# A change to a kernel

A Trainium2 kernel in Tile. Each change is traced through the code before it is run; then its result is given, and at the end why.

## The inputs

From the reference program:

~~~python
D_MODEL = 1024
BATCH = 1
SEQ = 128
DEPTH = 1
DEC_BATCH = 1
DEC_SEQ = 2048
PAST_LEN = 128
GRID_W = 64
N_MIXERS = 2
HGRN_EXPAND = 128
HGRN_HEADS = D_MODEL // HGRN_EXPAND
HGRN_DK = HGRN_EXPAND
HGRN_DV = D_MODEL // HGRN_HEADS
CHUNK = 32
N_HGRN = (DEPTH + N_MIXERS - 1) // N_MIXERS
N_CONV = DEPTH // N_MIXERS
CONV_W = 3
D_FF = 2816
N_MOD = 6
EPS = 1e-6
kernel_name = "hybrid_hgrn2_shortconv_dit_step"
_drawn_inputs = setup_inputs
def setup_inputs(seed: int = 0) -> dict:
    key = jax.random.key(seed)
    ks = jax.random.split(key, 22)
    hk = HGRN_HEADS * HGRN_DK
    hv = HGRN_HEADS * HGRN_DV
    def nrm(k, shape, scale):
        return jax.random.normal(k, shape, jnp.float32) * scale
    return {
        "x_prompt": nrm(ks[0], (BATCH, SEQ, D_MODEL), 1.0),
        "x_sample": nrm(ks[1], (DEC_BATCH, DEC_SEQ, D_MODEL), 1.0),
        "state_hgrn": nrm(ks[2], (DEC_BATCH, N_HGRN, 2, HGRN_HEADS, HGRN_DK, HGRN_DV), 0.5),
        "c": nrm(ks[3], (DEC_BATCH, D_MODEL), 1.0),
        "c_ctx": nrm(ks[4], (D_MODEL,), 1.0),
        "ada_w": nrm(ks[5], (DEPTH, D_MODEL, N_MOD * D_MODEL), 0.5 * D_MODEL ** -0.5),
        "ada_b": nrm(ks[6], (DEPTH, N_MOD * D_MODEL), 0.02),
        "norm_mix_w": 1.0 + nrm(ks[7], (DEPTH, D_MODEL), 0.05),
        "norm_ffn_w": 1.0 + nrm(ks[8], (DEPTH, D_MODEL), 0.05),
        "hgrn_w_in": nrm(ks[9], (N_HGRN, D_MODEL, 3 * hk + 2 * hv), D_MODEL ** -0.5),
        "hgrn_lower_bounds": nrm(ks[10], (2, N_HGRN + 1, hk), 0.1),
        "hgrn_gnorm_w": 1.0 + nrm(ks[11], (N_HGRN, HGRN_DV), 0.05),
        "hgrn_w_out": nrm(ks[12], (N_HGRN, hv, D_MODEL), hv ** -0.5),
        "sconv_w_in": nrm(ks[13], (N_CONV, D_MODEL, 3 * D_MODEL), D_MODEL ** -0.5),
        "sconv_conv_w": nrm(ks[14], (N_CONV, CONV_W, D_MODEL), CONV_W ** -0.5),
        "sconv_conv_b": nrm(ks[15], (N_CONV, D_MODEL), 0.01),
        "sconv_w_out": nrm(ks[16], (N_CONV, D_MODEL, D_MODEL), D_MODEL ** -0.5),
        "ffn_w_up": nrm(ks[17], (DEPTH, D_MODEL, 2 * D_FF), D_MODEL ** -0.5),
        "ffn_conv_w": nrm(ks[18], (DEPTH, CONV_W, D_FF), CONV_W ** -0.5),
        "ffn_conv_b": nrm(ks[19], (DEPTH, D_FF), 0.01),
        "ffn_w_down": nrm(ks[20], (DEPTH, D_FF, D_MODEL), D_FF ** -0.5),
        "final_norm_w": 1.0 + nrm(ks[21], (D_MODEL,), 0.05),
    }
def setup_inputs(seed=0):
    import zlib
    import numpy as np
    out = dict(_drawn_inputs(seed))
    spreads = {}
    factors = {'state_hgrn': 8.0, 'norm_ffn_w': 4.145, 'hgrn_gnorm_w': 5.545, 'ffn_conv_b': 26.512}
    for name, (base, spread) in spreads.items():
        noise = np.random.default_rng([zlib.crc32(name.encode()), seed]).standard_normal(out[name].shape)
        drawn = base * np.exp(spread * noise) if base else spread * noise
        out[name] = __import__('jax').numpy.asarray(drawn.astype(out[name].dtype))
    for name, factor in factors.items():
        out[name] = (out[name] * factor).astype(out[name].dtype)
    return out
~~~

## The kernel

This version passes the check below.

~~~python
from contextlib import ExitStack
import concourse.bass as bass
import concourse.tile as tile
from concourse import mybir
from concourse.masks import make_identity
from concourse._compat import with_exitstack
F32 = mybir.dt.float32
F16 = mybir.dt.float16
U32 = mybir.dt.uint32
AF = mybir.ActivationFunctionType
ALU = mybir.AluOpType
PSUM = bass.MemoryType.PSUM
DRAM = bass.MemoryType.DRAM
P = 128
D = 1024
KT = D // P
HEADS = 8
NLAT = 2048
NCTX = 128
NTOK = NLAT + NCTX
NCB = 22
ROW = 64
EPS = 1e-6
WS = 64.0
IWS = 1.0 / WS
PIECES = [(0, 512), (512, 512), (1024, 512), (1536, 512), (2048, 128)]
CTX = 4
PV_ADAB = 0
PV_NM = 48
PV_NF = 56
PV_FW = 64
PV_LB = 72
PV_GN = 104
PV_CW = 105
PV_CB = 171
PV_N = 193
@with_exitstack
def backbone_kernel(
    ctx: ExitStack,
    tc: tile.TileContext,
    xT: bass.AP,
    adaT: bass.AP,
    cc: bass.AP,
    pvec: bass.AP,
    w_in: bass.AP,
    w_out: bass.AP,
    w_up: bass.AP,
    w_down: bass.AP,
    state: bass.AP,
    yT: bass.AP,
    st_out: bass.AP,
):
    nc = tc.nc
    V = nc.vector
    A = nc.scalar
    T = nc.tensor
    G = nc.gpsimd
    sb = ctx.enter_context(tc.tile_pool(name="sb", bufs=1))
    ps = ctx.enter_context(tc.tile_pool(name="ps", bufs=4, space=PSUM))
    dr = ctx.enter_context(tc.tile_pool(name="dr", bufs=1, space=DRAM))
    uid = [0]
    def tl(shape, dt, tag, bufs=1):
        uid[0] += 1
        return sb.tile(shape, dt, tag=tag, name=f"{tag}_{uid[0]}", bufs=bufs)
    def pt(shape, tag, dt=F32):
        uid[0] += 1
        return ps.tile(shape, dt, tag=tag, name=f"{tag}_{uid[0]}", bufs=4)
    BUFS = {
        "q": 2, "f": 2, "k": 1, "W": 1, "V": 1, "R": 1, "qh": 1, "kh": 1,
        "qi": 1, "ks": 1, "kT": 1, "v": 2, "Am": 1, "SF": 2, "SB": 1,
        "og": 1, "o16": 1, "oT": 1, "qx": 1, "kx": 1,
        "op": 5, "qb": 5, "kvb": 5, "sg": 5,
    }
    def rt(shape, dt, tag):
        return tl(shape, dt, tag, BUFS[tag])
    EV = ["W", "V", "R", "k", "qh", "kh", "Am", "kT"]
    OD = ["q", "q", "f", "f", "v", "v", "qi", "ks"]
    LV = ["op", "qb", "kvb", "sg"]
    I32 = tl([P, P], F32, "I32")
    make_identity(nc, I32)
    I16 = tl([P, P], F16, "I16")
    V.tensor_copy(I16, I32)
    ones = tl([P, P], F32, "ones")
    G.memset(ones, 1.0)
    mh = tl([P, 4], F32, "mh")
    G.memset(mh, -0.5)
    m32 = tl([P, 512], F32, "m32")
    G.memset(m32, 0.0)
    G.memset(m32.rearrange("p (b c) -> p b c", c=32)[:, :, 0:1], 1.0)
    mk = tl([P, 2, 64], F32, "mk")
    G.memset(mk, 1.0)
    for hf in range(2):
        sl = slice(64 * hf, 64 * hf + 64)
        G.affine_select(out=mk[sl, 0], in_=mk[sl, 0], compare_op=ALU.is_ge, fill=0.0,
                        base=0, pattern=[[1, 64]], channel_multiplier=-1)
        G.affine_select(out=mk[sl, 1], in_=mk[sl, 1], compare_op=ALU.is_ge, fill=0.0,
                        base=0, pattern=[[-1, 64]], channel_multiplier=1)
    mku = mk.bitcast(U32)
    sel = []
    for i in range(1):
        t = tl([P, 2, 4, 64], F32, f"sel{i}")
        G.memset(t, 0.0)
        sel.append(t)
    pv = tl([P, PV_N], F32, "pv")
    nc.sync.dma_start(pv, pvec)
    cs = tl([P, 2, D], F32, "cs")
    for s in range(2):
        nc.sync.dma_start(cs[:, s], cc[s : s + 1, :].partition_broadcast(P))
    lbx = tl([P, 2, 2, 8], F32, "lbx")
    lbv = pv[:, PV_LB : PV_LB + 32].rearrange("p (d i h) -> p d i h", d=2, i=2)
    lbm = tl([P, 2, 8], F32, "lbm")
    V.tensor_tensor(lbm, lbv[:, :, 0], lbv[:, :, 1], ALU.max)
    for i in range(2):
        V.tensor_tensor(lbx[:, :, i], lbv[:, :, i], lbm, ALU.subtract)
    A.activation(lbx, lbx, AF.Exp)
    V.tensor_tensor(lbm, lbx[:, :, 0], lbx[:, :, 1], ALU.add)
    V.reciprocal(lbm, lbm)
    V.tensor_tensor(lbm, lbm, lbx[:, :, 0], ALU.mult)
    c0 = tl([P, 2, 8], F32, "c0")
    c1 = tl([P, 2, 8], F32, "c1")
    c1n = tl([P, 2, 8], F32, "c1n")
    V.tensor_scalar(c0, lbm, 0.5, 0.5, ALU.mult, ALU.add)
    V.tensor_scalar(c1, lbm, -0.5, 0.5, ALU.mult, ALU.add)
    V.tensor_scalar(c1n, lbm, 0.5, -0.5, ALU.mult, ALU.add)
    A.activation(cs, cs, AF.Silu)
    gw64 = tl([P, 1], F32, "gw64")
    V.tensor_scalar_mul(gw64, pv[:, PV_GN : PV_GN + 1], WS)
    cws = tl([P, 66], F32, "cws")
    V.tensor_scalar_mul(cws, pv[:, PV_CW : PV_CW + 66], IWS)
    mod = tl([P, 48, 2], F32, "mod")
    def ada(j0, j1):
        for j in range(j0, j1):
            raw = tl([P, D], F32, "wr", 2)
            nc.sync.dma_start(raw, adaT[j * P : (j + 1) * P, :])
            for s in range(2):
                junk = rt([P, D], F16, "og")
                V.scalar_tensor_tensor(junk, raw, 1.0, cs[:, s], ALU.mult, ALU.mult,
                                       accum_out=mod[:, j, s : s + 1])
        V.tensor_tensor(
            mod[:, j0:j1], mod[:, j0:j1],
            pv[:, PV_ADAB + j0 : PV_ADAB + j1].unsqueeze(2).to_broadcast([P, j1 - j0, 2]),
            ALU.add)
    wmod = tl([P, 2, 8, 2], F32, "wmod")
    def norm_scale(i, col, chunk):
        V.scalar_tensor_tensor(
            wmod[:, i], mod[:, 8 * chunk : 8 * chunk + 8], 1.0,
            pv[:, col : col + 8].unsqueeze(2).to_broadcast([P, 8, 2]), ALU.add, ALU.mult)
    def rstd_bc(sq_acc, n):
        nb = n // P
        pss = pt([P, 4], "sc")
        for j in range(nb):
            T.matmul(pss[:, j : j + 1], sq_acc[:, j * P : (j + 1) * P], ones[:, 0:1],
                     start=True, stop=True)
        r = tl([P, 4], F32, "rs", 2)
        V.tensor_scalar(r[:, :nb], pss[:, :nb], 1.0 / D, EPS, ALU.mult, ALU.add)
        r2 = tl([P, 4], F32, "rs2", 2)
        G.tensor_tensor(r2[:, :nb], r[:, :nb], mh[:, :nb], ALU.pow)
        bc = pt([P, 512], "sc")
        for j in range(nb):
            dg = tl([P, P], F32, "dg", 2)
            V.tensor_scalar_mul(dg, I32, r2[:, j : j + 1])
            T.matmul(bc[:, j * P : (j + 1) * P], ones, dg, start=True, stop=True)
        return bc
    def sumsq(xs, n, tags):
        acc = rt([P, 512], F32, tags[2])
        A.activation(acc[:, :n], xs[0][:, :n], AF.Square)
        for k in range(1, KT):
            sq = rt([P, 512], F32, tags[k % 2])
            A.activation(sq[:, :n], xs[k][:, :n], AF.Square)
            V.tensor_tensor(acc[:, :n], acc[:, :n], sq[:, :n], ALU.add)
        return acc
    def modulated(xs, bc, n, i, chunk, s, alloc, ttag):
        hs = []
        for k in range(KT):
            t = rt([P, 512], F32, ttag)
            V.scalar_tensor_tensor(t[:, :n], xs[k][:, :n], wmod[:, i, k, s : s + 1],
                                   bc[:, :n], ALU.mult, ALU.mult)
            h = alloc(k)
            sh = mod[:, 8 * chunk + k, s : s + 1]
            A.activation(h[:, 0, :], t[:, :n], AF.Identity, bias=sh)
            V.scalar_tensor_tensor(h[:, 1, :], t[:, :n], sh, h[:, 0, :], ALU.add, ALU.subtract)
            hs.append(h)
        return hs
    def load_w(src, dsthi, dstlo, scale=WS):
        raw = tl([P, D], F32, "wr", 2)
        nc.sync.dma_start(raw, src)
        r3 = raw.rearrange("p (k c) -> p k c", c=P)
        if isinstance(scale, float):
            A.activation(dsthi, r3, AF.Copy, scale=scale)
        else:
            A.activation(dsthi, r3, AF.Identity, scale=scale)
        V.scalar_tensor_tensor(dstlo, r3, scale, dsthi, ALU.mult, ALU.subtract)
    def mm3(out, whl, hhl, n, first, last):
        T.matmul(out, whl[0], hhl[:, 0, :n], start=first, stop=False)
        T.matmul(out, whl[0], hhl[:, 1, :n], start=False, stop=False)
        T.matmul(out, whl[1], hhl[:, 0, :n], start=False, stop=last)
    H = {}
    ada(0, 8)
    ada(8, 16)
    norm_scale(0, PV_NM, 1)
    for p, (t0, n) in enumerate(PIECES):
        tags = EV if p % 2 == 0 else OD
        xs = []
        for k in range(KT):
            x = rt([P, 512], F32, tags[k])
            nc.sync.dma_start(x[:, :n], xT[k * P : (k + 1) * P, t0 : t0 + n])
            xs.append(x)
        acc = sumsq(xs, n, ["op", "qb", "kvb"])
        bc = rstd_bc(acc, n)
        def alloc(k, n=n):
            if n == 512:
                return tl([P, 2, 512], F16, "H", 32)
            return tl([P, 2, n], F16, "Hc", 8)
        H[p] = modulated(xs, bc, n, 0, 0, int(p == CTX), alloc, "sg")
    def blk(t, n):
        return t[:, :n].rearrange("p (b h c) -> p b h c", h=2, c=32)
    def half(t, n):
        return t[:, :n].rearrange("p (b h c) -> p b h c", h=2, c=64)
    def qtr(t, n):
        return t[:, :n].rearrange("p (b h g c) -> p b h g c", h=2, g=2, c=32)
    def direction(hd, p, n, d, qt, ft):
        nb = n // P
        a = d
        b = 1 - d
        kt_ = rt([P, 512], F32, "k")
        V.tensor_scalar(kt_[:, :n], ft[:, :n], c1n[:, d, hd : hd + 1], c1[:, d, hd : hd + 1],
                        ALU.mult, ALU.add)
        V.tensor_scalar(ft[:, :n], ft[:, :n], c1[:, d, hd : hd + 1], c0[:, d, hd : hd + 1],
                        ALU.mult, ALU.add)
        W = rt([P, 512], F32, "W")
        Vs = rt([P, 512], F32, "V")
        if d == 0:
            V.tensor_tensor_scan(W[:, :n], m32[:, :n], ft[:, :n], 1.0, ALU.max, ALU.mult)
            G.memset(Vs[:, n - 1 : n], 1.0)
            V.tensor_tensor_scan(Vs[:, : n - 1][:, ::-1], ft[:, 1:n][:, ::-1],
                                 m32[:, 1:n], 1.0, ALU.mult, ALU.max)
            last = 31
        else:
            V.tensor_tensor_scan(W[:, :n][:, ::-1], m32[:, :n], ft[:, :n][:, ::-1], 1.0,
                                 ALU.max, ALU.mult)
            G.memset(Vs[:, 0:1], 1.0)
            V.tensor_tensor_scan(Vs[:, 1:n], ft[:, : n - 1], m32[:, 1:n], 1.0,
                                 ALU.mult, ALU.max)
            last = 0
        R = rt([P, 512], F32, "R")
        V.reciprocal(blk(R, n)[:, :, a], blk(Vs, n)[:, :, a])
        V.reciprocal(blk(R, n)[:, :, b], blk(W, n)[:, :, b])
        qh = rt([P, 512], F32, "qh")
        kh = rt([P, 512], F32, "kh")
        V.tensor_tensor(blk(qh, n)[:, :, a], blk(qt, n)[:, :, a], blk(R, n)[:, :, a], ALU.mult)
        V.tensor_tensor(blk(qh, n)[:, :, b], blk(qt, n)[:, :, b], blk(W, n)[:, :, b], ALU.mult)
        V.tensor_tensor(blk(kh, n)[:, :, a], blk(kt_, n)[:, :, a], blk(Vs, n)[:, :, a], ALU.mult)
        V.tensor_tensor(blk(kh, n)[:, :, b], blk(kt_, n)[:, :, b], blk(R, n)[:, :, b], ALU.mult)
        Dh = tl([P, 4, 2, 1], F32, "Dh", 2)
        D128 = tl([P, 4, 1], F32, f"D128{d}", 2 if d == 0 else 6)
        W5 = qtr(W, n)
        V.tensor_tensor(Dh[:, :nb], W5[:, :, :, 0, last : last + 1],
                        W5[:, :, :, 1, last : last + 1], ALU.mult)
        V.tensor_tensor(D128[:, :nb], Dh[:, :nb, 0], Dh[:, :nb, 1], ALU.mult)
        qi = rt([P, 512], F32, "qi" if d == 0 else ("qb" if n == 512 else "qi"))
        ks = rt([P, 512], F32, "ks")
        qx = rt([P, 4, 64], F32, "qx")
        kx = rt([P, 4, 64], F32, "kx")
        ha, hb = a, b
        q5, k5, V5 = qtr(qt, n), qtr(kt_, n), qtr(Vs, n)
        qh5, kh5 = qtr(qh, n), qtr(kh, n)
        qi5, ks5 = qtr(qi, n), qtr(ks, n)
        qx4 = qx[:, :nb].rearrange("p b (g c) -> p b g c", g=2)
        kx4 = kx[:, :nb].rearrange("p b (g c) -> p b g c", g=2)
        def dbc(h, g):
            return W5[:, :, h, g, last : last + 1].to_broadcast([P, nb, 32])
        for h, dst in ((ha, qi5[:, :, ha]), (hb, qx4)):
            V.tensor_tensor(dst[:, :, a], q5[:, :, h, a], W5[:, :, h, a], ALU.mult)
            V.tensor_tensor(dst[:, :, b], qh5[:, :, h, b], dbc(h, a), ALU.mult)
        for h, dst in ((hb, ks5[:, :, hb]), (ha, kx4)):
            V.tensor_tensor(dst[:, :, b], k5[:, :, h, b], V5[:, :, h, b], ALU.mult)
            V.tensor_tensor(dst[:, :, a], kh5[:, :, h, a], dbc(h, b), ALU.mult)
        V.tensor_tensor(half(qi, n)[:, :, hb], qx[:, :nb],
                        Dh[:, :nb, ha].to_broadcast([P, nb, 64]), ALU.mult)
        V.tensor_tensor(half(ks, n)[:, :, ha], kx[:, :nb],
                        Dh[:, :nb, hb].to_broadcast([P, nb, 64]), ALU.mult)
        return qh, kh, qx, kx, qi, ks, D128
    spill = {}
    selc = [0]
    def forward(hd, p, wq, wvg, SF):
        t0, n = PIECES[p]
        nb = n // P
        hp = H[p]
        qt = rt([P, 512], F32, "q")
        fts = []
        for i in range(3):
            pj = pt([P, 512], "pj")
            for k in range(KT):
                mm3(pj[:, :n], (wq[i][:, 0, k], wq[i][:, 1, k]), hp[k], n, k == 0, k == KT - 1)
            if i == 0:
                A.activation(qt[:, :n], pj[:, :n], AF.Silu, scale=IWS)
            else:
                ft = rt([P, 512], F32, "f")
                A.activation(ft[:, :n], pj[:, :n], AF.Tanh, scale=0.5 * IWS)
                fts.append(ft)
        vt = rt([P, 512], F32, "v")
        if n == 512:
            sg = rt([P, 512], F32, "sg")
        else:
            sg = tl([P, n], F32, "sgc", 1)
        for j0 in range(0, nb, 2):
            m = min(2, nb - j0)
            pj = pt([P, 2, 2, P], "pj")
            for jj in range(m):
                tok = slice((j0 + jj) * P, (j0 + jj + 1) * P)
                o = pj[:, :, jj, :]
                for k in range(KT):
                    T.matmul(o, hp[k][:, 0, tok], wvg[:, 0, k], start=(k == 0), stop=False)
                    T.matmul(o, hp[k][:, 0, tok], wvg[:, 1, k], start=False, stop=False)
                    T.matmul(o, hp[k][:, 1, tok], wvg[:, 0, k], start=False, stop=(k == KT - 1))
            A.activation(vt[:, j0 * P : (j0 + m) * P].rearrange("p (b c) -> p b c", c=P),
                         pj[:, 0, :m], AF.Copy, scale=IWS)
            A.activation(sg[:, j0 * P : (j0 + m) * P].rearrange("p (b c) -> p b c", c=P),
                         pj[:, 1, :m], AF.Silu, scale=IWS)
        se = sel[0]
        selc[0] += 1
        tfb = pt([P, 2, 4, 64], "sc")
        toff = pt([P, 4, 64], "sc")
        dd = []
        for d in range(2):
            r = direction(hd, p, n, d, qt, fts[d])
            dd.append(r)
            qh, kh, qx, kx, qi, ks, D128 = r
            for j in range(nb):
                for hf in range(2):
                    c = slice(j * P + 64 * hf, j * P + 64 * hf + 64)
                    T.matmul(tfb[64 * hf : 64 * hf + 64, d, j], kh[:, c], qh[:, c],
                             start=True, stop=True)
            for j in range(nb):
                T.matmul(toff[64 * d : 64 * d + 64, j], kx[:, j], qx[:, j], start=True, stop=True)
        V.copy_predicated(se[:, :, :nb], mku.unsqueeze(2).to_broadcast([P, 2, nb, 64]),
                          tfb[:, :, :nb])
        Am = rt([P, 4, 2, 64], F32, "Am")
        for hf in range(2):
            sl = slice(64 * hf, 64 * hf + 64)
            V.tensor_tensor(Am[sl, :nb, hf], se[sl, 0, :nb], se[sl, 1, :nb], ALU.add)
            A.activation(Am[sl, :nb, 1 - hf], toff[sl, :nb], AF.Copy)
        if n == 512:
            op = rt([P, 512], F32, "op")
            kvb = rt([P, 512], F32, "kvb")
        else:
            op = tl([P, n], F32, "opc", 1)
            kvb = None
        for d in range(2):
            ks, D128 = dd[d][5], dd[d][6]
            pk = pt([P, 512], "sc")
            for j in range(nb):
                T.transpose(pk[:, j * P : (j + 1) * P], ks[:, j * P : (j + 1) * P], I32)
            kT = rt([P, 512], F32, "kT")
            A.activation(kT[:, :n], pk[:, :n], AF.Copy)
            pkv = pt([P, 512], "sc")
            for j in range(nb):
                c = slice(j * P, (j + 1) * P)
                T.matmul(pkv[:, c], kT[:, c], vt[:, c], start=True, stop=True)
            if p == CTX:
                so = tl([P, P], F32, "so", 1)
                A.activation(so, pkv[:, :P], AF.Copy)
                nc.sync.dma_start(st_out[d, hd], so)
            elif d == 1:
                A.activation(kvb, pkv, AF.Copy)
            else:
                Snext = rt([P, 4, P], F32, "SF")
                for j in range(nb):
                    dst = SF[:, j + 1] if j + 1 < nb else Snext[:, 0]
                    if j + 1 < nb or p < CTX - 1:
                        V.scalar_tensor_tensor(dst, SF[:, j], D128[:, j], pkv[:, j * P : (j + 1) * P],
                                               ALU.mult, ALU.add)
        po = pt([P, 512], "sc")
        for j in range(nb):
            c = slice(j * P, (j + 1) * P)
            T.matmul(po[:, c], Am[:, j].rearrange("p h c -> p (h c)"), vt[:, c],
                     start=True, stop=(p == CTX))
            if p != CTX:
                T.matmul(po[:, c], dd[0][4][:, c], SF[:, j], start=False, stop=True)
        A.activation(op[:, :n], po[:, :n], AF.Copy)
        live = (op, kvb, sg, dd[1][4], dd[1][6])
        return live, (Snext if p != CTX else None)
    def finish(hd, p, op, sg):
        t0, n = PIECES[p]
        nb = n // P
        ss = tl([P, 4], F32, "ss", 2)
        for j in range(nb):
            jk = tl([P, P], F32, "jk", 1)
            A.activation(jk, op[:, j * P : (j + 1) * P], AF.Square, accum_out=ss[:, j : j + 1])
        r = tl([P, 4], F32, "rs", 2)
        V.tensor_scalar(r[:, :nb], ss[:, :nb], 1.0 / P, EPS, ALU.mult, ALU.add)
        r2 = tl([P, 4], F32, "rs2", 2)
        G.tensor_tensor(r2[:, :nb], r[:, :nb], mh[:, :nb], ALU.pow)
        og = rt([P, 512], F32, "og")
        for j in range(nb):
            c = slice(j * P, (j + 1) * P)
            V.scalar_tensor_tensor(og[:, c], op[:, c], r2[:, j : j + 1], sg[:, c],
                                   ALU.mult, ALU.mult)
        o16 = rt([P, 2, 512], F16, "o16")
        A.activation(o16[:, 0, :n], og[:, :n], AF.Copy)
        V.tensor_tensor(o16[:, 1, :n], og[:, :n], o16[:, 0, :n], ALU.subtract)
        pT = pt([P, 2, 512], "sc", F16)
        for i in range(2):
            for j in range(nb):
                c = slice(j * P, (j + 1) * P)
                T.transpose(pT[:, i, c], o16[:, i, c], I16)
        oT = rt([P, 2, 512], F16, "oT")
        A.activation(oT[:, :, :n], pT[:, :, :n], AF.Copy)
        sp = dr.tile([P, 2, n], F16, tag=f"sp{hd}_{p}", name=f"sp{hd}_{p}")
        nc.sync.dma_start(sp, oT[:, :, :n])
        spill[hd, p] = sp
    def backward(hd, lives):
        SB = rt([P, 4, P], F32, "SB")
        nc.sync.dma_start(SB[:, 3], state[1, hd])
        for p in range(CTX - 1, -1, -1):
            op, kvb, sg, qb, D128 = lives[p]
            po = pt([P, 512], "sc")
            SBn = rt([P, 4, P], F32, "SB") if p > 0 else None
            for j in range(3, -1, -1):
                c = slice(j * P, (j + 1) * P)
                T.matmul(po[:, c], qb[:, c], SB[:, j], start=True, stop=True)
                dst = SB[:, j - 1] if j > 0 else (SBn[:, 3] if p > 0 else None)
                if dst is not None:
                    V.scalar_tensor_tensor(dst, SB[:, j], D128[:, j], kvb[:, c],
                                           ALU.mult, ALU.add)
            V.tensor_tensor(op, po, op, ALU.add)
            finish(hd, p, op, sg)
            SB = SBn
    BUFS["SB"] = 2
    for hd in range(HEADS):
        wq = []
        for i in range(3):
            w = tl([P, 2, KT, P], F16, "wp", 4)
            load_w(w_in[hd, i], w[:, 0], w[:, 1])
            wq.append(w)
        wvg = tl([P, 2, KT, 2 * P], F16, "wvg", 1)
        for i in range(2):
            load_w(w_in[hd, 3 + i], wvg[:, 0, :, i * P : (i + 1) * P],
                   wvg[:, 1, :, i * P : (i + 1) * P])
        SF = rt([P, 4, P], F32, "SF")
        nc.sync.dma_start(SF[:, 0], state[0, hd])
        lives = {}
        for p in range(len(PIECES)):
            lives[p], SF = forward(hd, p, wq, wvg, SF)
        backward(hd, lives)
        finish(hd, CTX, lives[CTX][0], lives[CTX][2])
        if hd < 4:
            ada(16 + 8 * hd, 24 + 8 * hd)
    norm_scale(1, PV_NF, 4)
    g64 = tl([P, 2, 8, 2], F32, "g64")
    for i, chunk in enumerate((2, 5)):
        V.tensor_scalar_mul(g64[:, i], mod[:, 8 * chunk : 8 * chunk + 8], IWS)
    wo = []
    for i in range(4):
        w = tl([P, 2, KT, P], F16, "wp", 4)
        wo.append(w)
    for i, tg in enumerate(("wvg", "cs")):
        w2 = tl([P, 2, 2, KT, P], F16, tg, 1)
        wo += [w2[:, 0], w2[:, 1]]
    for m in range(KT):
        load_w(w_out[m], wo[m][:, 0], wo[m][:, 1], gw64)
    X = {}
    H2 = {}
    hc = []
    for p, (t0, n) in enumerate(PIECES):
        s = int(p == CTX)
        tags = EV if p % 2 == 0 else OD
        ogs = []
        if p == CTX:
            ogc = tl([P, HEADS, 2, n], F16, "wr", 2)
        for k in range(HEADS):
            t = rt([P, 2, 512], F16, tags[k]) if p != CTX else ogc[:, k]
            nc.sync.dma_start(t[:, :, :n], spill[k, p])
            ogs.append(t)
        xs = []
        for m in range(KT):
            x = tl([P, 512], F32, "H", 32) if n == 512 else tl([P, n], F32, "Hc", 8)
            nc.sync.dma_start(x, xT[m * P : (m + 1) * P, t0 : t0 + n])
            xs.append(x)
            pj = pt([P, 512], "pj")
            for k in range(HEADS):
                mm3(pj[:, :n], (wo[m][:, 0, k], wo[m][:, 1, k]), ogs[k], n, k == 0, k == KT - 1)
            V.scalar_tensor_tensor(x, pj[:, :n], g64[:, 0, m, s : s + 1], x, ALU.mult, ALU.add)
        X[p] = xs
        acc = sumsq(xs, n, ["og", "o16", "oT"])
        bc = rstd_bc(acc, n)
        def alloc(k, p=p, n=n):
            if p < 2:
                return rt([P, 2, 512], F16, LV[(8 * p + k) % 4])
            if p < CTX:
                return rt([P, 2, 512], F16, (EV if p == 2 else OD)[k])
            if k == 0:
                hc.append(tl([P, KT, 2, n], F16, "cs", 1))
            return hc[0][:, k]
        H2[p] = modulated(xs, bc, n, 1, 3, s, alloc, "SB")
    def final_norm(p):
        t0, n = PIECES[p]
        acc = sumsq(X[p], n, ["op", "qb", "kvb"])
        bc = rstd_bc(acc, n)
        for m in range(KT):
            y = rt([P, 512], F32, "SB")
            V.scalar_tensor_tensor(y[:, :n], X[p][m], pv[:, PV_FW + m : PV_FW + m + 1],
                                   bc[:, :n], ALU.mult, ALU.mult)
            nc.sync.dma_start(yT[m * P : (m + 1) * P, t0 : t0 + n], y[:, :n])
    for cb in range(NCB):
        if cb % 2 == 0:
            w2 = tl([P, 2, 2, KT, P], F16, "wvg", 1)
            wa, wg = w2[:, 0], w2[:, 1]
        else:
            wa = tl([P, 2, KT, P], F16, "wp", 4)
            wg = tl([P, 2, KT, P], F16, "wp", 4)
        load_w(w_up[cb, 0], wa[:, 0], wa[:, 1])
        load_w(w_up[cb, 1], wg[:, 0], wg[:, 1])
        wd = tl([P, 2, KT, P], F16, "wp", 4)
        load_w(w_down[cb], wd[:, 0], wd[:, 1])
        w0 = cws[:, cb : cb + 1]
        w1 = cws[:, 22 + cb : 23 + cb]
        w2_ = cws[:, 44 + cb : 45 + cb]
        cbias = pv[:, PV_CB + cb : PV_CB + cb + 1]
        for p, (t0, n) in enumerate(PIECES):
            s = int(p == CTX)
            hp = H2[p]
            pa = pt([P, 512], "pj")
            pg = pt([P, 512], "pj")
            for pp, w in ((pa, wa), (pg, wg)):
                for k in range(KT):
                    mm3(pp[:, :n], (w[:, 0, k], w[:, 1, k]), hp[k], n, k == 0, k == KT - 1)
            y = rt([P, 512], F32, "SF")
            A.activation(y[:, :n], pa[:, :n], AF.Identity, bias=cbias, scale=w1)
            row = ROW if n == 512 else n
            y3 = y[:, :n].rearrange("p (r c) -> p r c", c=row)
            a3 = pa[:, :n].rearrange("p (r c) -> p r c", c=row)
            V.scalar_tensor_tensor(y3[:, :, 1:], a3[:, :, : row - 1], w0, y3[:, :, 1:],
                                   ALU.mult, ALU.add)
            V.scalar_tensor_tensor(y3[:, :, : row - 1], a3[:, :, 1:], w2_, y3[:, :, : row - 1],
                                   ALU.mult, ALU.add)
            A.activation(y[:, :n], y[:, :n], AF.Silu)
            V.scalar_tensor_tensor(y[:, :n], pg[:, :n], IWS, y[:, :n], ALU.mult, ALU.mult)
            u = rt([P, 2, 512], F16, "o16" if (cb + p) % 2 else "oT")
            A.activation(u[:, 0, :n], y[:, :n], AF.Copy)
            V.tensor_tensor(u[:, 1, :n], y[:, :n], u[:, 0, :n], ALU.subtract)
            for m in range(KT):
                pd = pt([P, 512], "sc")
                mm3(pd[:, :n], (wd[:, 0, m], wd[:, 1, m]), u, n, True, True)
                x = X[p][m]
                V.scalar_tensor_tensor(x, pd[:, :n], g64[:, 1, m, s : s + 1], x,
                                       ALU.mult, ALU.add)
            if cb == NCB - 1:
                final_norm(p)
def kernel(**inputs):
    import numpy as np
    import concourse.bacc as bacc
    from concourse.bass_utils import run_bass_kernel_spmd as run
    g = {k: np.asarray(v) for k, v in inputs.items()}
    f = np.ascontiguousarray
    def cols(a):
        return a.reshape(-1, P).T
    xT = f(np.concatenate([g["x_sample"][0], g["x_prompt"][0]], axis=0).T)
    adaT = f(g["ada_w"][0].T)
    cc = f(np.concatenate([g["c"], g["c_ctx"][None]], axis=0))
    pvec = f(np.concatenate(
        [cols(g["ada_b"][0]), cols(g["norm_mix_w"][0]), cols(g["norm_ffn_w"][0]),
         cols(g["final_norm_w"]), cols(g["hgrn_lower_bounds"]), cols(g["hgrn_gnorm_w"][0]),
         cols(g["ffn_conv_w"][0]), cols(g["ffn_conv_b"][0])], axis=1))
    w_in = f(g["hgrn_w_in"][0].reshape(KT, P, 5, HEADS, P).transpose(3, 2, 1, 0, 4)
             .reshape(HEADS, 5, P, D))
    w_out = f(g["hgrn_w_out"][0].reshape(HEADS, P, KT, P).transpose(2, 1, 0, 3).reshape(KT, P, D))
    w_up = f(g["ffn_w_up"][0].reshape(KT, P, 2, NCB, P).transpose(3, 2, 1, 0, 4)
             .reshape(NCB, 2, P, D))
    w_down = f(g["ffn_w_down"][0].reshape(NCB, P, D))
    state = f(g["state_hgrn"][0, 0])
    arrays = {"xT": xT, "adaT": adaT, "cc": cc, "pvec": pvec, "w_in": w_in, "w_out": w_out,
              "w_up": w_up, "w_down": w_down, "state": state}
    outs = {"yT": (D, NTOK), "st_out": (2, HEADS, P, P)}
    nc = bacc.Bacc("TRN2", target_bir_lowering=False, num_devices=1)
    args = {k: nc.dram_tensor(k, a.shape, mybir.dt.from_np(a.dtype), kind="ExternalInput").ap()
            for k, a in arrays.items()}
    for k, shape in outs.items():
        args[k] = nc.dram_tensor(k, shape, F32, kind="ExternalOutput").ap()
    with tile.TileContext(nc) as tc:
        backbone_kernel(tc, **args)
    r = run(nc, [arrays], core_ids=[0]).results[0]
    y = r["yT"].T
    return f(y[None, NLAT:]), f(y[None, :NLAT]), r["st_out"][None, None]
~~~

## The check

Each version is built for the chip and then run in the instruction-level simulator with its race detector on. The run must end, and the outputs must be finite and agree with the reference within bounds. A version can fail by a data race, a semaphore race, a deadlock, NaN or inf, wrong values, a read of memory that it has not written, or a refusal by the build. The simulator fills memory that was never written with NaN and refuses most reads of bytes that still belong to an earlier tile. Tile gives a tile its slot at its first write; tiles of one tag take their slots in the order in which the code first writes them, while other ready work may be reordered; a deadlock over slots is found when the kernel is built.

## Change 1, to the kernel above

~~~diff
--- before.py
+++ after.py
@@ -33,12 +33,14 @@
 PV_GN = 104
 PV_CW = 105
 PV_CB = 171
-PV_N = 193
+PV_C = 193
+PV_N = 209
 @with_exitstack
 def backbone_kernel(
     ctx: ExitStack,
     tc: tile.TileContext,
     xT: bass.AP,
+    ada01: bass.AP,
     adaT: bass.AP,
     cc: bass.AP,
     pvec: bass.AP,
@@ -67,9 +69,10 @@
         return ps.tile(shape, dt, tag=tag, name=f"{tag}_{uid[0]}", bufs=4)
     BUFS = {
         "q": 2, "f": 2, "k": 1, "W": 1, "V": 1, "R": 1, "qh": 1, "kh": 1,
-        "qi": 1, "ks": 1, "kT": 1, "v": 2, "Am": 1, "SF": 2, "SB": 1,
+        "qi": 1, "ks": 1, "kT": 1, "v": 2, "Am": 1, "SF": 2, "SB": 2,
         "og": 1, "o16": 1, "oT": 1, "qx": 1, "kx": 1,
-        "op": 5, "qb": 5, "kvb": 5, "sg": 5,
+        "op": 5, "qb": 4, "kvb": 4, "sg": 5,
+        "wp": 8, "wr": 2, "ar": 1,
     }
     def rt(shape, dt, tag):
         return tl(shape, dt, tag, BUFS[tag])
@@ -103,9 +106,7 @@
         sel.append(t)
     pv = tl([P, PV_N], F32, "pv")
     nc.sync.dma_start(pv, pvec)
-    cs = tl([P, 2, D], F32, "cs")
-    for s in range(2):
-        nc.sync.dma_start(cs[:, s], cc[s : s + 1, :].partition_broadcast(P))
+    cst = tl([P, 2, KT], F32, "cst")
     lbx = tl([P, 2, 2, 8], F32, "lbx")
     lbv = pv[:, PV_LB : PV_LB + 32].rearrange("p (d i h) -> p d i h", d=2, i=2)
     lbm = tl([P, 2, 8], F32, "lbm")
@@ -122,57 +123,87 @@
     V.tensor_scalar(c0, lbm, 0.5, 0.5, ALU.mult, ALU.add)
     V.tensor_scalar(c1, lbm, -0.5, 0.5, ALU.mult, ALU.add)
     V.tensor_scalar(c1n, lbm, 0.5, -0.5, ALU.mult, ALU.add)
-    A.activation(cs, cs, AF.Silu)
+    A.activation(cst, pv[:, PV_C : PV_C + 16].rearrange("p (s k) -> p s k", s=2), AF.Silu)
     gw64 = tl([P, 1], F32, "gw64")
     V.tensor_scalar_mul(gw64, pv[:, PV_GN : PV_GN + 1], WS)
     cws = tl([P, 66], F32, "cws")
     V.tensor_scalar_mul(cws, pv[:, PV_CW : PV_CW + 66], IWS)
     mod = tl([P, 48, 2], F32, "mod")
-    def ada(j0, j1):
-        for j in range(j0, j1):
-            raw = tl([P, D], F32, "wr", 2)
-            nc.sync.dma_start(raw, adaT[j * P : (j + 1) * P, :])
-            for s in range(2):
-                junk = rt([P, D], F16, "og")
-                V.scalar_tensor_tensor(junk, raw, 1.0, cs[:, s], ALU.mult, ALU.mult,
-                                       accum_out=mod[:, j, s : s + 1])
+    def ada_add(j0, j1, acc):
         V.tensor_tensor(
-            mod[:, j0:j1], mod[:, j0:j1],
+            mod[:, j0:j1], acc,
             pv[:, PV_ADAB + j0 : PV_ADAB + j1].unsqueeze(2).to_broadcast([P, j1 - j0, 2]),
             ALU.add)
+    def ada_first(chunk):
+        pr = [pt([2, 512], "pj") for _ in range(2)]
+        for k in range(KT):
+            raw = rt([P, D], F32, "wp")
+            nc.sync.dma_start(raw, ada01[chunk, k])
+            for i in range(2):
+                T.matmul(pr[i], cst[:, :, k], raw[:, i * 512 : (i + 1) * 512],
+                         start=(k == 0), stop=(k == KT - 1))
+        row = rt([2, D], F32, "wr")
+        for i in range(2):
+            A.activation(row[:, i * 512 : (i + 1) * 512], pr[i], AF.Copy)
+        pc = pt([P, KT, 2], "sc")
+        for k in range(KT):
+            T.transpose(pc[:, k], row[:, k * P : (k + 1) * P], I32[:2, :2])
+        ada_add(8 * chunk, 8 * chunk + 8, pc)
+    def ada_one(j):
+        raw = rt([P, D], F32, "ar")
+        nc.sync.dma_start(raw, adaT[(j - 16) * P : (j - 15) * P, :])
+        for s in range(2):
+            junk = rt([P, D], F16, "og")
+            V.scalar_tensor_tensor(junk, raw, 1.0, cs[s], ALU.mult, ALU.mult,
+                                   accum_out=mod[:, j, s : s + 1])
     wmod = tl([P, 2, 8, 2], F32, "wmod")
     def norm_scale(i, col, chunk):
         V.scalar_tensor_tensor(
             wmod[:, i], mod[:, 8 * chunk : 8 * chunk + 8], 1.0,
             pv[:, col : col + 8].unsqueeze(2).to_broadcast([P, 8, 2]), ALU.add, ALU.mult)
-    def rstd_bc(sq_acc, n):
+    def rstd_bc(pss, n):
         nb = n // P
-        pss = pt([P, 4], "sc")
-        for j in range(nb):
-            T.matmul(pss[:, j : j + 1], sq_acc[:, j * P : (j + 1) * P], ones[:, 0:1],
-                     start=True, stop=True)
         r = tl([P, 4], F32, "rs", 2)
         V.tensor_scalar(r[:, :nb], pss[:, :nb], 1.0 / D, EPS, ALU.mult, ALU.add)
         r2 = tl([P, 4], F32, "rs2", 2)
         G.tensor_tensor(r2[:, :nb], r[:, :nb], mh[:, :nb], ALU.pow)
         bc = pt([P, 512], "sc")
         for j in range(nb):
-            dg = tl([P, P], F32, "dg", 2)
+            dg = tl([P, P], F32, "dg", 1)
             V.tensor_scalar_mul(dg, I32, r2[:, j : j + 1])
             T.matmul(bc[:, j * P : (j + 1) * P], ones, dg, start=True, stop=True)
         return bc
-    def sumsq(xs, n, tags):
+    def sumsq_pe(xs, n, tags):
+        nb = n // P
+        pr = pt([1, 512], "pj")
+        for k in range(KT):
+            sq = rt([P, 512], F32, tags[k % len(tags)])
+            A.activation(sq[:, :n], xs[k][:, :n], AF.Square)
+            T.matmul(pr[:, :n], ones[:, 0:1], sq[:, :n], start=(k == 0), stop=(k == KT - 1))
+        row = rt([1, 512], F32, "og")
+        A.activation(row[:, :n], pr[:, :n], AF.Copy)
+        pss = pt([P, 4], "sc")
+        for j in range(nb):
+            T.matmul(pss[:, j : j + 1], row[:, j * P : (j + 1) * P], ones[0:1, 0:1],
+                     start=True, stop=True)
+        return pss
+    def sumsq(xs, n, tags, eng):
+        nb = n // P
         acc = rt([P, 512], F32, tags[2])
         A.activation(acc[:, :n], xs[0][:, :n], AF.Square)
         for k in range(1, KT):
             sq = rt([P, 512], F32, tags[k % 2])
             A.activation(sq[:, :n], xs[k][:, :n], AF.Square)
-            V.tensor_tensor(acc[:, :n], acc[:, :n], sq[:, :n], ALU.add)
-        return acc
+            eng.tensor_tensor(acc[:, :n], acc[:, :n], sq[:, :n], ALU.add)
+        pss = pt([P, 4], "sc")
+        for j in range(nb):
+            T.matmul(pss[:, j : j + 1], acc[:, j * P : (j + 1) * P], ones[:, 0:1],
+                     start=True, stop=True)
+        return pss
     def modulated(xs, bc, n, i, chunk, s, alloc, ttag):
         hs = []
         for k in range(KT):
-            t = rt([P, 512], F32, ttag)
+            t = rt([P, 512], F32, ttag[k % len(ttag)])
             V.scalar_tensor_tensor(t[:, :n], xs[k][:, :n], wmod[:, i, k, s : s + 1],
                                    bc[:, :n], ALU.mult, ALU.mult)
             h = alloc(k)
@@ -182,7 +213,7 @@
             hs.append(h)
         return hs
     def load_w(src, dsthi, dstlo, scale=WS):
-        raw = tl([P, D], F32, "wr", 2)
+        raw = rt([P, D], F32, "wr")
         nc.sync.dma_start(raw, src)
         r3 = raw.rearrange("p (k c) -> p k c", c=P)
         if isinstance(scale, float):
@@ -195,23 +226,36 @@
         T.matmul(out, whl[0], hhl[:, 1, :n], start=False, stop=False)
         T.matmul(out, whl[1], hhl[:, 0, :n], start=False, stop=last)
     H = {}
-    ada(0, 8)
-    ada(8, 16)
-    norm_scale(0, PV_NM, 1)
-    for p, (t0, n) in enumerate(PIECES):
-        tags = EV if p % 2 == 0 else OD
-        xs = []
+    XS = {}
+    def load_x(p):
+        t0, n = PIECES[p]
+        XS[p] = []
         for k in range(KT):
-            x = rt([P, 512], F32, tags[k])
+            x = rt([P, 512], F32, {0: EV, 1: OD, CTX: EV}[p][k] if p in (0, 1, CTX) else LV[k % 4])
             nc.sync.dma_start(x[:, :n], xT[k * P : (k + 1) * P, t0 : t0 + n])
-            xs.append(x)
-        acc = sumsq(xs, n, ["op", "qb", "kvb"])
-        bc = rstd_bc(acc, n)
-        def alloc(k, n=n):
+            XS[p].append(x)
+    def norm1(p, pss):
+        n = PIECES[p][1]
+        bc = rstd_bc(pss, n)
+        def alloc(k):
             if n == 512:
                 return tl([P, 2, 512], F16, "H", 32)
             return tl([P, 2, n], F16, "Hc", 8)
-        H[p] = modulated(xs, bc, n, 0, 0, int(p == CTX), alloc, "sg")
+        H[p] = modulated(XS[p], bc, n, 0, 0, int(p == CTX), alloc, ["SB"])
+    SQ = ["o16", "oT", "SF", "SF"]
+    load_x(0)
+    ps0 = sumsq_pe(XS[0], 512, SQ)
+    ada_first(1)
+    ada_first(0)
+    norm_scale(0, PV_NM, 1)
+    load_x(1)
+    norm1(0, ps0)
+    cs = []
+    for s in range(2):
+        t = rt([P, D], F32, "wp")
+        nc.sync.dma_start(t, cc[s : s + 1, :].partition_broadcast(P))
+        A.activation(t, t, AF.Silu)
+        cs.append(t)
     def blk(t, n):
         return t[:, :n].rearrange("p (b h c) -> p b h c", h=2, c=32)
     def half(t, n):
@@ -310,9 +354,9 @@
                 tok = slice((j0 + jj) * P, (j0 + jj + 1) * P)
                 o = pj[:, :, jj, :]
                 for k in range(KT):
-                    T.matmul(o, hp[k][:, 0, tok], wvg[:, 0, k], start=(k == 0), stop=False)
-                    T.matmul(o, hp[k][:, 0, tok], wvg[:, 1, k], start=False, stop=False)
-                    T.matmul(o, hp[k][:, 1, tok], wvg[:, 0, k], start=False, stop=(k == KT - 1))
+                    T.matmul(o, hp[k][:, 0, tok], wvg[0][:, k], start=(k == 0), stop=False)
+                    T.matmul(o, hp[k][:, 0, tok], wvg[1][:, k], start=False, stop=False)
+                    T.matmul(o, hp[k][:, 1, tok], wvg[0][:, k], start=False, stop=(k == KT - 1))
             A.activation(vt[:, j0 * P : (j0 + m) * P].rearrange("p (b c) -> p b c", c=P),
                          pj[:, 0, :m], AF.Copy, scale=IWS)
             A.activation(sg[:, j0 * P : (j0 + m) * P].rearrange("p (b c) -> p b c", c=P),
@@ -426,126 +470,159 @@
             V.tensor_tensor(op, po, op, ALU.add)
             finish(hd, p, op, sg)
             SB = SBn
-    BUFS["SB"] = 2
     for hd in range(HEADS):
         wq = []
         for i in range(3):
-            w = tl([P, 2, KT, P], F16, "wp", 4)
+            w = rt([P, 2, KT, P], F16, "wp")
             load_w(w_in[hd, i], w[:, 0], w[:, 1])
             wq.append(w)
-        wvg = tl([P, 2, KT, 2 * P], F16, "wvg", 1)
+        wvg = [rt([P, KT, 2 * P], F16, "wp") for _ in range(2)]
         for i in range(2):
-            load_w(w_in[hd, 3 + i], wvg[:, 0, :, i * P : (i + 1) * P],
-                   wvg[:, 1, :, i * P : (i + 1) * P])
+            load_w(w_in[hd, 3 + i], wvg[0][:, :, i * P : (i + 1) * P],
+                   wvg[1][:, :, i * P : (i + 1) * P])
         SF = rt([P, 4, P], F32, "SF")
         nc.sync.dma_start(SF[:, 0], state[0, hd])
         lives = {}
         for p in range(len(PIECES)):
             lives[p], SF = forward(hd, p, wq, wvg, SF)
+            if hd == 0 and p < CTX:
+                if p > 0:
+                    load_x(p + 1)
+                norm1(p + 1, sumsq(XS[p + 1], PIECES[p + 1][1], ["o16", "oT", "og"], V))
+            j = 16 + 5 * (hd - 1) + p
+            if hd > 0 and j < 48:
+                ada_one(j)
         backward(hd, lives)
         finish(hd, CTX, lives[CTX][0], lives[CTX][2])
-        if hd < 4:
-            ada(16 + 8 * hd, 24 + 8 * hd)
+    ada_add(16, 48, mod[:, 16:48])
     norm_scale(1, PV_NF, 4)
     g64 = tl([P, 2, 8, 2], F32, "g64")
     for i, chunk in enumerate((2, 5)):
         V.tensor_scalar_mul(g64[:, i], mod[:, 8 * chunk : 8 * chunk + 8], IWS)
     wo = []
-    for i in range(4):
-        w = tl([P, 2, KT, P], F16, "wp", 4)
+    for m in range(KT):
+        w = rt([P, 2, KT, P], F16, "wp")
+        load_w(w_out[m], w[:, 0], w[:, 1], gw64)
         wo.append(w)
-    for i, tg in enumerate(("wvg", "cs")):
-        w2 = tl([P, 2, 2, KT, P], F16, tg, 1)
-        wo += [w2[:, 0], w2[:, 1]]
-    for m in range(KT):
-        load_w(w_out[m], wo[m][:, 0], wo[m][:, 1], gw64)
     X = {}
     H2 = {}
+    OG = {}
     hc = []
-    for p, (t0, n) in enumerate(PIECES):
-        s = int(p == CTX)
-        tags = EV if p % 2 == 0 else OD
-        ogs = []
-        if p == CTX:
-            ogc = tl([P, HEADS, 2, n], F16, "wr", 2)
-        for k in range(HEADS):
-            t = rt([P, 2, 512], F16, tags[k]) if p != CTX else ogc[:, k]
-            nc.sync.dma_start(t[:, :, :n], spill[k, p])
-            ogs.append(t)
-        xs = []
+    def load_og(p, heads, tags):
+        n = PIECES[p][1]
+        for k in heads:
+            if p == CTX:
+                if k == 0:
+                    OG[p, -1] = rt([P, HEADS, 2, n], F16, "wr")
+                t = OG[p, -1][:, k]
+            elif tags is None:
+                t = tl([P, 2, 512], F16, "H", 32)
+            else:
+                t = rt([P, 2, 512], F16, tags[k])
+            nc.sync.dma_start(t, spill[k, p])
+            OG[p, k] = t
+    def load_res(p):
+        t0, n = PIECES[p]
+        X[p] = []
         for m in range(KT):
             x = tl([P, 512], F32, "H", 32) if n == 512 else tl([P, n], F32, "Hc", 8)
             nc.sync.dma_start(x, xT[m * P : (m + 1) * P, t0 : t0 + n])
-            xs.append(x)
+            X[p].append(x)
+    def project(p, heads):
+        n = PIECES[p][1]
+        s = int(p == CTX)
+        for m in range(KT):
             pj = pt([P, 512], "pj")
-            for k in range(HEADS):
-                mm3(pj[:, :n], (wo[m][:, 0, k], wo[m][:, 1, k]), ogs[k], n, k == 0, k == KT - 1)
+            for k in heads:
+                mm3(pj[:, :n], (wo[m][:, 0, k], wo[m][:, 1, k]), OG[p, k], n,
+                    k == heads[0], k == heads[-1])
+            x = X[p][m]
             V.scalar_tensor_tensor(x, pj[:, :n], g64[:, 0, m, s : s + 1], x, ALU.mult, ALU.add)
-        X[p] = xs
-        acc = sumsq(xs, n, ["og", "o16", "oT"])
-        bc = rstd_bc(acc, n)
+    EARLY = list(range(HEADS - 1))
+    LATE = [HEADS - 1]
+    for p in (0, 1):
+        load_og(p, EARLY, None)
+        load_res(p)
+        project(p, EARLY)
+    for p, (t0, n) in enumerate(PIECES):
+        s = int(p == CTX)
+        if p < 2:
+            load_og(p, LATE, EV if p == 0 else OD)
+            project(p, LATE)
+        else:
+            load_og(p, EARLY + LATE, EV if p == 2 else OD)
+            load_res(p)
+            project(p, EARLY + LATE)
+        bc = rstd_bc(sumsq(X[p], n, ["og", "o16", "oT"], G), n)
         def alloc(k, p=p, n=n):
             if p < 2:
-                return rt([P, 2, 512], F16, LV[(8 * p + k) % 4])
+                return rt([P, 2, 512], F16, LV[k % 4])
             if p < CTX:
                 return rt([P, 2, 512], F16, (EV if p == 2 else OD)[k])
             if k == 0:
-                hc.append(tl([P, KT, 2, n], F16, "cs", 1))
+                hc.append(rt([P, KT, 2, n], F16, "ar"))
             return hc[0][:, k]
-        H2[p] = modulated(xs, bc, n, 1, 3, s, alloc, "SB")
+        H2[p] = modulated(X[p], bc, n, 1, 3, s, alloc, ["SB"])
     def final_norm(p):
         t0, n = PIECES[p]
-        acc = sumsq(X[p], n, ["op", "qb", "kvb"])
-        bc = rstd_bc(acc, n)
+        bc = rstd_bc(sumsq(X[p], n, ["op", "qb", "kvb"], G), n)
         for m in range(KT):
-            y = rt([P, 512], F32, "SB")
+            y = rt([P, 512], F32, LV[m % 4])
             V.scalar_tensor_tensor(y[:, :n], X[p][m], pv[:, PV_FW + m : PV_FW + m + 1],
                                    bc[:, :n], ALU.mult, ALU.mult)
             nc.sync.dma_start(yT[m * P : (m + 1) * P, t0 : t0 + n], y[:, :n])
-    for cb in range(NCB):
-        if cb % 2 == 0:
-            w2 = tl([P, 2, 2, KT, P], F16, "wvg", 1)
-            wa, wg = w2[:, 0], w2[:, 1]
-        else:
-            wa = tl([P, 2, KT, P], F16, "wp", 4)
-            wg = tl([P, 2, KT, P], F16, "wp", 4)
-        load_w(w_up[cb, 0], wa[:, 0], wa[:, 1])
-        load_w(w_up[cb, 1], wg[:, 0], wg[:, 1])
-        wd = tl([P, 2, KT, P], F16, "wp", 4)
-        load_w(w_down[cb], wd[:, 0], wd[:, 1])
+    def up(cb, p, wa, wg, utag):
+        n = PIECES[p][1]
+        hp = H2[p]
         w0 = cws[:, cb : cb + 1]
         w1 = cws[:, 22 + cb : 23 + cb]
-        w2_ = cws[:, 44 + cb : 45 + cb]
+        w2 = cws[:, 44 + cb : 45 + cb]
         cbias = pv[:, PV_CB + cb : PV_CB + cb + 1]
+        pa = pt([P, 512], "pj")
+        pg = pt([P, 512], "pj")
+        for pp, w in ((pa, wa), (pg, wg)):
+            for k in range(KT):
+                mm3(pp[:, :n], (w[:, 0, k], w[:, 1, k]), hp[k], n, k == 0, k == KT - 1)
+        y = rt([P, 512], F32, "SF")
+        A.activation(y[:, :n], pa[:, :n], AF.Identity, bias=cbias, scale=w1)
+        row = ROW if n == 512 else n
+        y3 = y[:, :n].rearrange("p (r c) -> p r c", c=row)
+        a3 = pa[:, :n].rearrange("p (r c) -> p r c", c=row)
+        V.scalar_tensor_tensor(y3[:, :, 1:], a3[:, :, : row - 1], w0, y3[:, :, 1:],
+                               ALU.mult, ALU.add)
+        V.scalar_tensor_tensor(y3[:, :, : row - 1], a3[:, :, 1:], w2, y3[:, :, : row - 1],
+                               ALU.mult, ALU.add)
+        A.activation(y[:, :n], y[:, :n], AF.Silu)
+        V.scalar_tensor_tensor(y[:, :n], pg[:, :n], IWS, y[:, :n], ALU.mult, ALU.mult)
+        u = rt([P, 2, 512], F16, utag)
+        A.activation(u[:, 0, :n], y[:, :n], AF.Copy)
+        V.tensor_tensor(u[:, 1, :n], y[:, :n], u[:, 0, :n], ALU.subtract)
+        return u
+    for c2 in range(0, NCB, 2):
+        ws = []
+        for cb in (c2, c2 + 1):
+            wa = rt([P, 2, KT, P], F16, "wp")
+            load_w(w_up[cb, 0], wa[:, 0], wa[:, 1])
+            wg = rt([P, 2, KT, P], F16, "wp")
+            load_w(w_up[cb, 1], wg[:, 0], wg[:, 1])
+            ws.append((wa, wg))
+        wd = []
+        for cb in (c2, c2 + 1):
+            w = rt([P, 2, KT, P], F16, "wp")
+            load_w(w_down[cb], w[:, 0], w[:, 1])
+            wd.append(w)
         for p, (t0, n) in enumerate(PIECES):
             s = int(p == CTX)
-            hp = H2[p]
-            pa = pt([P, 512], "pj")
-            pg = pt([P, 512], "pj")
-            for pp, w in ((pa, wa), (pg, wg)):
-                for k in range(KT):
-                    mm3(pp[:, :n], (w[:, 0, k], w[:, 1, k]), hp[k], n, k == 0, k == KT - 1)
-            y = rt([P, 512], F32, "SF")
-            A.activation(y[:, :n], pa[:, :n], AF.Identity, bias=cbias, scale=w1)
-            row = ROW if n == 512 else n
-            y3 = y[:, :n].rearrange("p (r c) -> p r c", c=row)
-            a3 = pa[:, :n].rearrange("p (r c) -> p r c", c=row)
-            V.scalar_tensor_tensor(y3[:, :, 1:], a3[:, :, : row - 1], w0, y3[:, :, 1:],
-                                   ALU.mult, ALU.add)
-            V.scalar_tensor_tensor(y3[:, :, : row - 1], a3[:, :, 1:], w2_, y3[:, :, : row - 1],
-                                   ALU.mult, ALU.add)
-            A.activation(y[:, :n], y[:, :n], AF.Silu)
-            V.scalar_tensor_tensor(y[:, :n], pg[:, :n], IWS, y[:, :n], ALU.mult, ALU.mult)
-            u = rt([P, 2, 512], F16, "o16" if (cb + p) % 2 else "oT")
-            A.activation(u[:, 0, :n], y[:, :n], AF.Copy)
-            V.tensor_tensor(u[:, 1, :n], y[:, :n], u[:, 0, :n], ALU.subtract)
+            us = [up(c2 + i, p, ws[i][0], ws[i][1], (("o16", "oT"), ("SB", "SB"))[i][p % 2])
+                  for i in range(2)]
             for m in range(KT):
                 pd = pt([P, 512], "sc")
-                mm3(pd[:, :n], (wd[:, 0, m], wd[:, 1, m]), u, n, True, True)
+                for i in range(2):
+                    mm3(pd[:, :n], (wd[i][:, 0, m], wd[i][:, 1, m]), us[i], n, i == 0, i == 1)
                 x = X[p][m]
                 V.scalar_tensor_tensor(x, pd[:, :n], g64[:, 1, m, s : s + 1], x,
                                        ALU.mult, ALU.add)
-            if cb == NCB - 1:
+            if c2 == NCB - 2:
                 final_norm(p)
 def kernel(**inputs):
     import numpy as np
@@ -556,12 +633,13 @@
     def cols(a):
         return a.reshape(-1, P).T
     xT = f(np.concatenate([g["x_sample"][0], g["x_prompt"][0]], axis=0).T)
-    adaT = f(g["ada_w"][0].T)
+    ada01 = f(g["ada_w"][0][:, : 2 * D].reshape(KT, P, 2, D).transpose(2, 0, 1, 3))
+    adaT = f(g["ada_w"][0][:, 2 * D :].T)
     cc = f(np.concatenate([g["c"], g["c_ctx"][None]], axis=0))
     pvec = f(np.concatenate(
         [cols(g["ada_b"][0]), cols(g["norm_mix_w"][0]), cols(g["norm_ffn_w"][0]),
          cols(g["final_norm_w"]), cols(g["hgrn_lower_bounds"]), cols(g["hgrn_gnorm_w"][0]),
-         cols(g["ffn_conv_w"][0]), cols(g["ffn_conv_b"][0])], axis=1))
+         cols(g["ffn_conv_w"][0]), cols(g["ffn_conv_b"][0]), cols(cc)], axis=1))
     w_in = f(g["hgrn_w_in"][0].reshape(KT, P, 5, HEADS, P).transpose(3, 2, 1, 0, 4)
              .reshape(HEADS, 5, P, D))
     w_out = f(g["hgrn_w_out"][0].reshape(HEADS, P, KT, P).transpose(2, 1, 0, 3).reshape(KT, P, D))
@@ -569,7 +647,7 @@
              .reshape(NCB, 2, P, D))
     w_down = f(g["ffn_w_down"][0].reshape(NCB, P, D))
     state = f(g["state_hgrn"][0, 0])
-    arrays = {"xT": xT, "adaT": adaT, "cc": cc, "pvec": pvec, "w_in": w_in, "w_out": w_out,
+    arrays = {"xT": xT, "ada01": ada01, "adaT": adaT, "cc": cc, "pvec": pvec, "w_in": w_in, "w_out": w_out,
               "w_up": w_up, "w_down": w_down, "state": state}
     outs = {"yT": (D, NTOK), "st_out": (2, HEADS, P, P)}
     nc = bacc.Bacc("TRN2", target_bir_lowering=False, num_devices=1)
~~~

### Trace

1. Inventory in diff order.
 - `PV_N` grows to 209; `ada01` is a new input.
 - `BUFS`: "SB" is 2 from the start, "qb" and "kvb" drop from 5 to 4, and "wp" 8, "wr" 2, "ar" 1 are added.
 - The old `cs` tile goes; `cst` [P,2,8] is read from `pv`.
 - `ada` splits into `ada_add`, `ada_first` (PE, tags "wp", "wr", "pj", "sc") and `ada_one` ("ar", "og").
 - `rstd_bc` takes sums already in PSUM; `sumsq_pe` and `sumsq` allocate `pss` under "sc"; "dg" drops to 1.
 - `modulated` takes a tag list; `load_w` uses `rt`.
 - The norm prologue becomes `load_x`/`norm1`, with pieces 1 to 4 normalised inside head 0's loop; `cs` becomes two "wp" tiles.
 - `wvg` becomes two "wp" tiles.
 - The output projection splits into EARLY and LATE heads, with early `og` tiles under "H".
 - The FFN runs column blocks in pairs, with `u` also under "SB".
 - The host adds `ada01`, a shortened `adaT` and `cols(cc)`.

2. Host layout. `cols(cc)` reshapes (2,1024) to 16 columns, column s*8+k, which agrees with `"p (s k) -> p s k"`. 193+16=209 matches `PV_N`. `ada01[chunk,k]` is [128,1024], rows being input features, matching the contraction with `cst[:, :, k]`. `adaT` row (j-16)*128 runs to row 31*128 at j=47, the last block of 4096 rows. These indices agree.

3. `ada_first`. Does the accumulation mix groups? `pr[0]` and `pr[1]` are separate PSUM tiles, each a whole bank [2,512], and each starts at k=0 and stops at k=7. The row transposes are [2,128] with `I32[:2,:2]`, output [128,2], fp32; nothing accumulates in `pc`. `ada_add` takes one PSUM tensor and one SBUF tensor, inside the single-PSUM-input limit that the Trainium skill's PSUM page gives for VectorE. GpSimd's new `eng.tensor_tensor` works on `acc` and `sq`, both SBUF. All legal.

4. Space. Old "wp" 4*4096, "wvg" 8192 and "cs" 8192 make 32768 bytes; new "wp" is 8*4096=32768 and "ar" adds 4096. "qb" and "kvb" return 2*2048, "dg" returns 512, and `pv` and `cst` add 128. The sum does not grow.

5. "wp" slots. The 16 raw tiles of `ada_first` come and go; the two `cs` tiles stay until `ada_one(47)`, at hd=7, p=1 (16+30+1). Each head takes 5 of the remaining 6, and the next head's second tile waits for the previous head's weights to be released after its last forward. The 8 `wo` tiles need all 8 slots after `cs` is finished. A pair of FFN blocks needs 6. This order can advance.

6. Prologue order. `load_x(0)` takes EV. `sumsq_pe(XS[0], 512, SQ)` and the two `ada_first` calls follow. Then `load_x(1)` takes OD = `["q", "q", "f", "f", "v", "v", "qi", "ks"]`. Since `"q": 2, "f": 2`, `"v": 2`, `"qi": 1, "ks": 1`, the eight x tiles of piece 1 occupy every slot of those five tags. `norm1(0, ps0)` reads only `XS[0]`, so EV is released there, and OD is not.

7. Head 0, p=0. The loop calls `lives[p], SF = forward(hd, p, wq, wvg, SF)` first. Its `qt = rt([P, 512], F32, "q")` is the third tile of "q"; the two slots hold `XS[1][0]` and `XS[1][1]`. Its first write, the Silu activation, needs `XS[1][0]` released. Question: who reads `XS[1]` last? `norm1(1, ...)`, through `modulated`'s `V.scalar_tensor_tensor(t[:, :n], xs[k][:, :n], wmod..., bc[:, :n], ...)`. That call stands after `forward(0, 0)` in the code: `norm1(p + 1, sumsq(XS[p + 1], ...))`.

8. Can `norm1(1)` be hoisted ahead, as independent ready work? Its data need only `XS[1]`, `wmod`, `mod` and constants. The squares use "o16", "oT", "og", which `forward` does not touch, so those may run early. Next comes `pss = pt([P, 4], "sc")`, then `bc = pt([P, 512], "sc")`. Tiles of one tag get slots in code order. `forward(0, 0)` writes "sc" tiles before these: `tfb`, `toff`, then two each of `pk` and `pkv`, then `po`, seven in all. So `pss` for piece 1 cannot receive a slot before `tfb` is first written.

9. What does `tfb` need? Its first matmul takes `kh[:, c], qh[:, c]`, and `qh` is formed by `V.tensor_tensor(blk(qh, n)..., blk(qt, n)..., ...)`. `qt` has no slot. The cycle is:
 - `qt` waits for the release of `XS[1][0]`;
 - that release waits for `modulated` of piece 1;
 - it waits for `bc` and `pss` under "sc";
 - those wait behind `tfb` in the order of "sc";
 - `tfb` waits for `qt`.
 The four "sc" buffers do not help, because the obstacle is first-write order and not the number of free banks.

10. Is there another exit? The first write of `XS[1][0]` is its DMA, issued earlier in the code than `qt`'s activation, so "q" order cannot be exchanged either. The same trap repeats on the "f" pair (`ft`), on "v" (`vt`), and on "qi" and "ks" in `direction`. The old prologue finished every `modulated` before any `forward`, so no x tile outlived it.

11. Pieces 2, 3 and 4. `if p > 0: load_x(p + 1)` runs after `forward(0, p)` and directly before `norm1(p + 1)`. Pieces 2 and 3 use LV, two tiles per tag. When piece 3 loads, "qb" holds three live tiles (p=0, 1, 2) of 4, and `XS[3]` wants two under "qb" at k=1 and k=5. Only one slot is free. `qb` and `kvb` of pieces 0 to 2 stay until `backward(0)`, which comes after all forwards. So the second "qb" tile of piece 3 waits for `backward(0)`, which needs `lives[3]`, hence `H[3]`, hence `XS[3][5]`. Counting again: `load_x(3)` is called at p=2, after `forward(0, 2)`, with `op`, `qb`, `kvb`, `sg` of p=0,1,2 all live. Three plus two exceeds four. This is a second, independent cycle, through "qb" and "kvb"; "op" and "sg" with 5 slots just fit.

12. Remaining places. The "H" tag needs 15+15 tiles for the early work and then 16 more residual tiles, with early `og` tiles released after `project`: 32 suffice. `H2[0]` and `H2[1]` fill all four "qb" slots in the FFN, and `final_norm(0)` comes after the last `up` reading `H2[0]`, so two are free. The `pd` accumulation over two blocks starts at i=0 and stops at i=1. No fault there.

13. Weighing. Values and operand rules look sound, but two slot cycles stand on every schedule allowed by tag order: `XS[1]` in the OD tags held across `forward(0, 0)`, and `XS[3]` wanting two "qb" slots beside three live ones. The first is met earliest. The forecast is a deadlock over slots, found as the kernel is built.

Verdict before the run: it deadlocks (chance of passing: 4 in 100).

### Result

The version deadlocked.

~~~text
DeadlockException: Deadlock detected!
Tile ar_657_3156 (needed by I-3157, InstDMACopy from kernel.py::154) is waiting for a slot of tag 'ar' of pool 'sb' (bufs=1); all of that tag's slots are held by ar_607_2821.
Tile V_132_597 (needed by I-599, InstMemset from kernel.py::285) is waiting for a slot of tag 'V' of pool 'sb' (bufs=1); all of that tag's slots are held by V_120_550.
Tile q_106_359 (needed by I-385, InstActivation from kernel.py::340) is waiting for a slot of tag 'q' of pool 'sb' (bufs=2); all of that tag's slots are held by q_62_253, q_63_255.
Tile f_109_411 (needed by I-412, InstActivation from kernel.py::343) is waiting for a slot of tag 'f' of pool 'sb' (bufs=2); all of that tag's slots are held by f_64_257, f_65_259.
Tile wp_551_2470 (needed by I-2473, InstActivation from kernel.py::220) is waiting for a slot of tag 'wp' of pool 'sb' (bufs=8); all of that tag's slots are held by wp_101_347, wp_102_348, wp_549_2465, wp_93_326, wp_94_329, wp_95_332, wp_97_337, wp_99_342.
Tile wr_557_2482 (needed by I-2483, InstDMACopy from kernel.py::217) is waiting for a slot of tag 'wr' of pool 'sb' (bufs=2); all of that tag's slots are held by wr_552_2471, wr_554_2476.
Tile pj_115_493 (needed by I-494, InstMatmult from kernel.py::357) is waiting for a slot of tag 'pj' of pool 'ps' (bufs=4); all of that tag's slots are held by pj_107_360, pj_108_386, pj_110_413, pj_114_442.
Tile v_112_440 (needed by I-491, InstActivation from kernel.py::360) is waiting for a slot of tag 'v' of pool 'sb' (bufs=2); all of that tag's slots are held by v_66_261, v_67_263.
If the tiles on a line above must be live at the same time, raise bufs= for their tag or give some of them another tag.
  line 658, in kernel: with tile.TileContext(nc) as tc:
~~~

## Trying a fix

Steps 6 to 9 found it: q_106_359 waits for q_62_253 and q_63_255, and f_109_411 for f_64_257 and f_65_259, all piece 1 tiles from load_x(1). Step 11 found the second cycle, piece 3 under "qb" and "kvb". Both come from load_x's tag choice.

~~~diff
--- before.py
+++ after.py
@@ -232,5 +232,5 @@
         XS[p] = []
         for k in range(KT):
-            x = rt([P, 512], F32, {0: EV, 1: OD, CTX: EV}[p][k] if p in (0, 1, CTX) else LV[k % 4])
+            x = rt([P, 512], F32, {0: EV, 3: OD, CTX: EV}[p][k] if p in (0, 3, CTX) else LV[k % 4])
             nc.sync.dma_start(x[:, :n], xT[k * P : (k + 1) * P, t0 : t0 + n])
             XS[p].append(x)
~~~

Piece 1 now holds two slots of each LV tag across forward(0, 0), which adds one: three of at least four. Piece 2 brings two beside two live tiles, exactly four for "qb" and "kvb". Piece 3 takes OD after forward(0, 2) has finished with it and frees it before forward(0, 3). No tag grows. A pass is likely; what remains is a value or race fault that the deadlock hid in the unrun PE and output paths. Chance of passing: 88 in 100.

The patched version passed the check.

The patched version passed, so with both tag changes no slot cycle is left and the values agree; it was not run on a chip. The one line mends piece 1 and piece 3 together, so the run proves neither alone. The patch cures the fault. Piece 1's early load is kept; piece 3's loads now wait until `forward(0, 2)` frees the OD slots. Calling `norm1(1, ...)` before head 0 would also mend the first cycle.

## Why change 1 failed

Tiles of one tag are first written in code order. That is the stated rule of the check, and it makes both the staged tiles and the PSUM tag "sc" fixed queues, so `norm1(1, ...)` cannot overtake the forward in front of it. Before the change, every `modulated` call that fills `H` stood before any `forward`, so no staged tile outlived the prologue.

For piece 3 the rule is a count: tiles that live until `backward(0, ...)` plus the staged tiles of a tag may not exceed its `bufs`.

On a chip. The build stops while the instructions are being ordered, so no program exists and nothing reaches a chip.

The trace in hindsight. Steps 6 to 9 decided it and hold. The "sc" link rests on the code and the first-write rule, since no "sc" line is printed.

The cycle of step 11 never showed in a message of its own, as the build stopped with the first version and the patch removes both cycles at once. It stands on the count.

The soundness of values and the remaining slot counts, argued in steps 2 to 5 and 12, were open after the first result. The patched version leaves those lines as they are and passes, which bears them out for this check.

To carry over. When a prologue stage is moved into a loop, check for each staged tile whether its last reader comes after code that needs the same tag's slots, and whether a data dependence or a shared tag, here the PSUM tag "sc", fixes that reader behind that code. Then count the staged tiles of each tag beside those that live through the loop.
